# A change to a kernel

A Trainium2 kernel in Tile. Each change is traced through the code before it is run; then its result is given, and at the end why.

## The inputs

From the reference program:

~~~python
D_MODEL = 1024
BATCH = 1
SEQ = 1024
DEPTH = 1
CHUNK = 64
N_PAST_CHUNKS = 8
BAND = (N_PAST_CHUNKS + 1) * CHUNK
ATT_HEADS = 8
ATT_HEAD_DIM = 64
ATT_WIDTH = ATT_HEADS * ATT_HEAD_DIM
MAX_REL = 256
N_REL = 2 * MAX_REL + 1
DN_HEADS = 4
DN_HEAD_DIM = 128
DN_WIDTH = DN_HEADS * DN_HEAD_DIM
CONV_K = 4
D_FF = 4 * D_MODEL
EPS = 1e-6
SPLITS = [ATT_WIDTH, 2 * ATT_WIDTH, 3 * ATT_WIDTH,
          3 * ATT_WIDTH + 3 * DN_WIDTH,
          3 * ATT_WIDTH + 4 * DN_WIDTH,
          3 * ATT_WIDTH + 4 * DN_WIDTH + DN_HEADS]
IN_COLS = 3 * ATT_WIDTH + 4 * DN_WIDTH + 2 * DN_HEADS
kernel_name = "hymba_chunkattn_gdn_hybrid"
_drawn_inputs = setup_inputs
def setup_inputs(seed: int = 0) -> dict:
    key = jax.random.key(seed)
    ks = jax.random.split(key, 16)
    f32 = jnp.float32
    def nrm(k, shape, s):
        return jax.random.normal(k, shape, f32) * s
    x = nrm(ks[0], (BATCH, SEQ, D_MODEL), 1.0)
    mix_norm_gain = 1.0 + nrm(ks[1], (DEPTH, D_MODEL), 0.05)
    w_in = nrm(ks[2], (DEPTH, D_MODEL, IN_COLS), D_MODEL ** -0.5)
    att_q_gain = 1.0 + nrm(ks[3], (DEPTH, ATT_HEAD_DIM), 0.05)
    att_k_gain = 1.0 + nrm(ks[4], (DEPTH, ATT_HEAD_DIM), 0.05)
    rel_bias = nrm(ks[5], (DEPTH, ATT_HEADS, N_REL), 0.2)
    att_out_gain = 1.0 + nrm(ks[6], (DEPTH, ATT_WIDTH), 0.05)
    dn_conv_w = nrm(ks[7], (DEPTH, CONV_K, 3 * DN_WIDTH), CONV_K ** -0.5)
    dn_a_log = jnp.log(jax.random.uniform(ks[8], (DEPTH, DN_HEADS), f32, 1.0, 16.0))
    dt = jnp.exp(jax.random.uniform(ks[9], (DEPTH, DN_HEADS), f32,
                                    float(np.log(1e-3)), float(np.log(1e-1))))
    dn_dt_bias = dt + jnp.log(-jnp.expm1(-dt))
    dn_out_gain = 1.0 + nrm(ks[10], (DEPTH, DN_HEAD_DIM), 0.05)
    w_out = nrm(ks[11], (DEPTH, D_MODEL, D_MODEL), D_MODEL ** -0.5)
    ffn_norm_gain = 1.0 + nrm(ks[12], (DEPTH, D_MODEL), 0.05)
    w_ff1 = nrm(ks[13], (DEPTH, D_MODEL, D_FF), D_MODEL ** -0.5)
    w_ff2 = nrm(ks[14], (DEPTH, D_FF, D_MODEL), D_FF ** -0.5)
    return {"x": x, "mix_norm_gain": mix_norm_gain, "w_in": w_in,
            "att_q_gain": att_q_gain, "att_k_gain": att_k_gain, "rel_bias": rel_bias,
            "att_out_gain": att_out_gain, "dn_conv_w": dn_conv_w, "dn_a_log": dn_a_log,
            "dn_dt_bias": dn_dt_bias, "dn_out_gain": dn_out_gain, "w_out": w_out,
            "ffn_norm_gain": ffn_norm_gain, "w_ff1": w_ff1, "w_ff2": w_ff2}
def setup_inputs(seed=0):
    import zlib
    import numpy as np
    out = dict(_drawn_inputs(seed))
    spreads = {}
    factors = {'dn_out_gain': 2.783, 'att_k_gain': 2.688}
    for name, (base, spread) in spreads.items():
        noise = np.random.default_rng([zlib.crc32(name.encode()), seed]).standard_normal(out[name].shape)
        drawn = base * np.exp(spread * noise) if base else spread * noise
        out[name] = __import__('jax').numpy.asarray(drawn.astype(out[name].dtype))
    for name, factor in factors.items():
        out[name] = (out[name] * factor).astype(out[name].dtype)
    return out
~~~

## The kernel

This version passes the check below. Parts that the changes do not touch are left out, as marked.

~~~python
from contextlib import ExitStack
import concourse.bass as bass
import concourse.tile as tile
from concourse import bass_utils, mybir
from concourse.masks import make_identity
from concourse._compat import with_exitstack
F32 = mybir.dt.float32
F32R = mybir.dt.float32r
AF = mybir.ActivationFunctionType
ALU = mybir.AluOpType
AX = mybir.AxisListType
P = 128
SEQ = 1024
DM = 1024
NKT = DM // P
NT = SEQ // P
TH = 512
TPH = TH // P
ATT_H = 8
ATT_D = 64
MAX_REL = 256
DN_H = 4
CONV_K = 4
DFF = 4 * DM
FB = 512
EPS = 1e-6
NEG = -1.0e30
AQ, AK, AV = 0, 512, 1024
DQ, DK, DV = 1536, 2048, 2560
DG, DAB = 3072, 3584
WIN = 640
N_W = 10
ORDER = "OSMOSMFSOMOSMSL"
LATE = 2
EARLY = 5
RS = "a"
NV = 6
WV = 2.5
@with_exitstack
def hymba_kernel(
    ctx: ExitStack,
    tc: tile.TileContext,
    x: bass.AP,
    x_t: bass.AP,
    mix_gain: bass.AP,
    w_in: bass.AP,
    q_gain: bass.AP,
    k_gain: bass.AP,
    bias_win: bass.AP,
    att_gain: bass.AP,
    conv_w: bass.AP,
    a_log: bass.AP,
    dt_bias: bass.AP,
    dn_gain: bass.AP,
    w_out: bass.AP,
    ffn_gain: bass.AP,
    w_ff1: bass.AP,
    w_ff2: bass.AP,
    out: bass.AP,
):
    nc = tc.nc
    PS = bass.MemoryType.PSUM
    cpool = ctx.enter_context(tc.tile_pool(name="cpool", bufs=1))
    spool = ctx.enter_context(tc.tile_pool(name="spool", bufs=12))
    dram = ctx.enter_context(tc.tile_pool(name="dram", bufs=1, space=bass.MemoryType.DRAM))
    quarters = ctx.enter_context(tc.tile_pool(name="quarters", bufs=6))
    mixer = ctx.enter_context(ExitStack())
    slots = {"x": 2, "jq": 2, "jv": 2, "jg": 2, "raw": 2, "cv": 5, "pp": 7, "dk": 8, "wr": 3, "on": 2, "wh": N_W,
             "u": 24, "wl": N_W}
    pools = {tag: mixer.enter_context(tc.tile_pool(name="pool_" + tag, bufs=n)) for tag, n in slots.items()}
    mpool = mixer.enter_context(tc.tile_pool(name="mpool", bufs=1))
    ps_a = mixer.enter_context(tc.tile_pool(name="ps_a", bufs=3, space=PS))
    ps_t = mixer.enter_context(tc.tile_pool(name="ps_t", bufs=2, space=PS))
    ps_o = mixer.enter_context(tc.tile_pool(name="ps_o", bufs=1, space=PS))
    ps_d = mixer.enter_context(tc.tile_pool(name="ps_d", bufs=2, space=PS))
    def page(tag, name, dt=F32, w=512):
        return pools[tag].tile([P, w], dt, tag=tag, name=name, bufs=slots[tag])
    def quarter(name, dt=F32):
        return quarters.tile([P, 4 * 512], dt, tag="m", name=name, bufs=6)
    def q4(t):
        return t.rearrange("p (k c) -> p k c", k=4)
    def part(t, i):
        return t[:, i * 512:(i + 1) * 512]
    def small(st, name, n):
        return spool.tile([P, 16 if st == "t" else 8], F32, tag="sm" + st, name=name)[:, 0:n]
    def bank(pool, name):
        return pool.tile([P, 512], F32, tag="bk", name=name)
    def b4(ap):
        return ap.rearrange("p (a b) -> p a b", a=4)
    ident = cpool.tile([P, P], F32, name="ident")
    make_identity(nc, ident)
    tri_u = mpool.tile([P, P], F32, name="tri_u")
    tri_s = mpool.tile([P, P], F32, name="tri_s")
    ones = cpool.tile([P, P], F32, name="ones")
    nc.gpsimd.memset(ones, 1.0)
    for t, pat, cm, base in ((tri_u, 1, -1, 0), (tri_s, -1, 1, -1)):
        nc.gpsimd.affine_select(
            out=t, in_=ones, pattern=[[pat, P]], compare_op=ALU.is_ge,
            fill=0.0, base=base, channel_multiplier=cm,
        )
    tri_ur = mpool.tile([P, P], F32R, name="tri_ur")
    tri_sr = mpool.tile([P, P], F32R, name="tri_sr")
    nc.vector.tensor_copy(tri_ur, tri_u)
    nc.vector.tensor_copy(tri_sr, tri_s)
    mhalf = cpool.tile([P, 16], F32, name="mhalf")
    nc.gpsimd.memset(mhalf, -0.5)
    def rsqrt(st, ss, n, scale, eps, name, out=None):
        eng = nc.vector if st in RS else nc.gpsimd
        v = small(st, name + "_v", n)
        eng.tensor_scalar(v, ss, scale, eps, ALU.mult, ALU.add)
        y = small(st, name + "_y", n)
        nc.gpsimd.tensor_tensor(y, v, mhalf[:, 0:n], ALU.pow)
        t = small(st, name + "_t", n)
        r = small(st, name + "_r", n) if out is None else out
        eng.tensor_tensor(t, y, y, ALU.mult)
        if st in RS:
            nc.vector.scalar_tensor_tensor(t, t, -0.5, v, ALU.mult, ALU.mult)
            nc.vector.scalar_tensor_tensor(r, t, 1.5, y, ALU.add, ALU.mult)
            return r
        nc.gpsimd.tensor_tensor(t, t, v, ALU.mult)
        nc.gpsimd.tensor_scalar(t, t, -0.5, 1.5, ALU.mult, ALU.add)
        nc.gpsimd.tensor_tensor(r, y, t, ALU.mult)
        return r
    def split(src, hi, lo, hi_eng, lo_eng):
        if hi_eng is nc.scalar:
            nc.scalar.copy(hi, src)
        else:
            hi_eng.tensor_copy(hi, src)
        lo_eng.tensor_tensor(lo, src, hi.bitcast(F32), ALU.subtract)
    lo_turn = [0]
    def load_w(src, name, tags=("wh", "wl")):
        raw = page("wr", name + "_r")
        nc.sync.dma_start(out=raw, in_=src)
        hi = page(tags[0], name + "_h", F32R)
        lo = page(tags[1], name + "_l", F32R)
        lo_turn[0] += 1
        split(raw, hi, lo, nc.scalar, nc.gpsimd if lo_turn[0] % 2 else nc.vector)
        return hi, lo
    def mm3(ps, terms):
        n = 3 * len(terms)
        i = 0
        for (ah, al), (bh, bl) in terms:
            for a, b in ((ah, bh), (ah, bl), (al, bh)):
                nc.tensor.matmul(ps, a, b, start=(i == 0), stop=(i == n - 1))
                i += 1
    mgain = cpool.tile([P, NKT], F32, name="mgain")
    r_col = cpool.tile([P, NT], F32, name="r_col")
    r_row, w_dk, squares = [None, None], [], [[None, None], [None, None]]
    u_low = [quarter(f"ul1_{i}", F32R) for i in range(2)]
    u = [[(page("u", f"uh{hf}_{k}", F32R), part(u_low[k // 4], k % 4) if hf else page("u", f"ul{hf}_{k}", F32R))
          for k in range(NKT)] for hf in range(2)]
    def load_xt(hf, k):
        raw = page("dk", f"xt{hf}{k}")
        nc.sync.dma_start(out=raw, in_=x_t[k, :, hf * TH:(hf + 1) * TH])
        if not hf and not k:
            nc.sync.dma_start(out=mgain, in_=mix_gain)
        hi, lo = u[hf][k]
        nc.scalar.mul(hi, raw, mgain[:, k:k + 1])
        nc.vector.scalar_tensor_tensor(lo, raw, mgain[:, k:k + 1], hi.bitcast(F32), ALU.mult, ALU.subtract)
        acc = squares[hf][k % 2]
        if acc is None:
            squares[hf][k % 2] = acc = page("pp", f"xs{hf}{k}")
            nc.scalar.activation(acc, raw, AF.Square)
        else:
            nc.scalar.activation(raw, raw, AF.Square)
            (nc.gpsimd if k % 2 else nc.vector).tensor_tensor(acc, acc, raw, ALU.add)
    for k in range(NKT):
        w_dk.append(load_w(w_in[k * P:(k + 1) * P, DK:DK + 512], f"wdk_{k}"))
        load_xt(0, k)
    def row_load(src, w, name):
        t = mpool.tile([P, w], F32, name=name)
        nc.sync.dma_start(out=t, in_=src.partition_broadcast(P))
        return t
    fgain = cpool.tile([P, NKT], F32, name="fgain")
    nc.sync.dma_start(out=fgain, in_=ffn_gain)
    gqk = mpool.tile([P, 3], F32, name="gqk")
    for i, src in enumerate((q_gain, k_gain)):
        for r0 in (0, 64):
            nc.sync.dma_start(out=gqk[r0:r0 + 64, i:i + 1], in_=src)
    nc.vector.scalar_tensor_tensor(gqk[:, 2:3], gqk[:, 0:1], ATT_D ** -0.5, gqk[:, 1:2], ALU.mult, ALU.mult)
    again = mpool.tile([P, 4], F32, name="again")
    nc.sync.dma_start(out=again, in_=att_gain)
    dtb = row_load(dt_bias, DN_H, "dtb")
    nea = row_load(a_log, DN_H, "nea")
    nc.scalar.activation(nea, nea, AF.Exp)
    nc.vector.tensor_scalar(nea, nea, -1.0, None, ALU.mult)
    cw = mpool.tile([P, 12, CONV_K], F32, name="cw")
    nc.sync.dma_start(out=cw, in_=conv_w)
    nc.vector.tensor_scalar(cw, cw, 0.5, None, ALU.mult)
    dng = mpool.tile([P, 1], F32, name="dng")
    nc.sync.dma_start(out=dng, in_=dn_gain)
    wab = mpool.tile([P, NKT, 8], F32, name="wab")
    nc.sync.dma_start(out=wab, in_=w_in[:, DAB:DAB + 8].rearrange("(k p) c -> p k c", p=P))
    wab2 = mpool.tile([P, NKT, 16], F32R, name="wab2")
    split(wab, wab2[:, :, 0:8], wab2[:, :, 8:16], nc.scalar, nc.vector)
    state = [mpool.tile([P, 4, P], F32, name=f"state{i}") for i in range(2)]
    nc.gpsimd.memset(state[0], 0.0)
    q_dr = dram.tile([NT, 64, 2, 2, 512], F32, name="q_dr")
    k_dr = dram.tile([4, 2, P, SEQ], F32, name="k_dr")
    v_dr = dram.tile([NT, P, 512], F32, name="v_dr")
    dq_dr = dram.tile([NT, P, 4, P], F32, name="dq_dr")
    dv_dr = dram.tile([NT, P, 4, P], F32, name="dv_dr")
    dg_dr = dram.tile([NT, P, 4, P], F32, name="dg_dr")
    a_dr = dram.tile([NT, P, 512], F32, name="a_dr")
    x_dr = dram.tile([NT * 4, 32, 4, 32], F32, name="x_dr")
    y_dr = dram.tile([NT * 4, 32, 4, 32], F32, name="y_dr")
    kt_dr = dram.tile([NT, P, 512], F32, name="kt_dr")
    h_dr = dram.tile([2, 2, P, 4, TH], F32, name="h_dr")
    f_dr = dram.tile([DFF // P, P, SEQ], F32, name="f_dr")
    mix = [[None, None], [None, None]]
    def row_scales(squares, hf, name, col, row):
        ps = bank(ps_t, f"{name}col{hf}")
        for q in range(TPH):
            for i, acc in enumerate(squares):
                nc.tensor.matmul(ps[:, q:q + 1], acc[:, q * P:(q + 1) * P], ones[:, 0:1], start=(i == 0),
                                 stop=(i == len(squares) - 1))
        rsqrt("a", ps[:, 0:TPH], TPH, 1.0 / DM, EPS, f"{name}{hf}", col)
        ps = bank(ps_t, f"{name}row{hf}")
        for q in range(TPH):
            nc.tensor.matmul(ps[:, q * P:(q + 1) * P], col[:, q:q + 1].broadcast_to([P, P]), ident,
                             start=True, stop=True)
        nc.scalar.copy(row, ps)
    def interleave(*gens, until=None):
        done = [0.0] * len(gens)
        live = set(range(len(gens)))
        while live:
            i = min(live, key=lambda k: done[k])
            g, w = gens[i]
            try:
                done[i] += next(g) / w
            except StopIteration:
                live.discard(i)
                if i == until:
                    return
    def load_block(col, name):
        return [load_w(w_in[k * P:(k + 1) * P, col:col + 512], f"{name}_{k}") for k in range(NKT)]
    def proj_T(u, w, ct, name):
        ps = bank(ps_a, name)
        s = slice(ct * P, (ct + 1) * P)
        mm3(ps, [((w[k][0][:, s], w[k][1][:, s]), u[k]) for k in range(NKT)])
        return ps
    def proj_N(u, w, t, name):
        ps = bank(ps_a, name)
        s = slice(t * P, (t + 1) * P)
        mm3(ps, [((u[k][0][:, s], u[k][1][:, s]), w[k]) for k in range(NKT)])
        return ps
    def silu2(y, dst, name):
        th = page("cv", name + "_th")
        nc.scalar.activation(th, y, AF.Tanh)
        nc.vector.scalar_tensor_tensor(dst, th, 1.0, y, ALU.add, ALU.mult)
    def spill(dst, hf, ct, src):
        nc.sync.dma_start(out=dst[4 * hf:4 * hf + 4, :, ct, :].rearrange("c p t -> p c t"), in_=b4(src))
    def first_proj(hf, pools):
        ps = [bank(p, f"dk{hf}{ct}_ps") for ct, p in enumerate(pools)]
        for k in range(NKT):
            (ah, al), (bh, bl) = w_dk[k], u[hf][k]
            for ct in range(len(ps)):
                s = slice(ct * P, (ct + 1) * P)
                for m, (a, b) in enumerate(((ah, bh), (ah, bl), (al, bh))):
                    nc.tensor.matmul(ps[ct], a[:, s], b, start=(k + m == 0), stop=(k == NKT - 1 and m == 2))
        return ps
    def delta_proj(u, col, base, name, dst, res=None, w=None, first=None):
        w = w or load_block(col, f"w{name}")
        tl = mpool.tile([P, 4, 3], F32, name=f"tl{name}")
# ... lines 265 to 296 left out
    def gate_proj(u):
        w = load_block(DG, "wg")
        for hf in range(2):
            for ct in range(4):
                n = f"g{hf}{ct}"
                ps = proj_T(u[hf], w, ct, n + "_ps")
                y = page("cv", n + "_y")
                nc.vector.scalar_tensor_tensor(y, ps, 0.5, r_row[hf], ALU.mult, ALU.mult)
                silu2(y, y, n)
                spill(dg_dr, hf, ct, y)
                yield 5200
    def ab_proj(u):
# ... lines 309 to 320 left out
        def s3(ap):
            return ap.rearrange("p (t c) -> p t c", c=4)
        lo, hi, a, b, m, g, e = (mpool.tile([P, 32], F32, name=f"ab_{k}") for k in ("lo", "hi", "a", "b", "m", "g", "e"))
# ... lines 324 to 335 left out
        beta = mpool.tile([P, 32], F32, name="beta")
# ... lines 337 to 342 left out
        edec = mpool.tile([P, 3, 32], F32, name="edec")
        nc.scalar.activation(edec.rearrange("p a b -> p (a b)"), dps[:, 0:96], AF.Exp)
        br, br2, nbr, ned = (mpool.tile([P, 32], F32, name=k) for k in ("br", "br2", "nbr", "ned"))
        nc.vector.tensor_scalar(ned, edec[:, 0, :], -1.0, None, ALU.mult)
        gh = mpool.tile([P, 32], F32R, name="gh")
        gl = mpool.tile([P, 32], F32, name="gl")
# ... lines 349 to 351 left out
    mark = mpool.tile([P, 1], F32, name="mark")
    def att_proj(u, col, kind):
        w = load_block(col, f"wa{kind}")
        for t in range(NT):
            n = f"a{kind}{t}"
            ps = proj_N(u[t // TPH], w, t % TPH, n + "_ps")
            if kind == "v":
                vs = page("raw", n + "_s", w=516)[:, 0:512]
                nc.scalar.mul(vs, ps, r_col[:, t:t + 1])
                nc.sync.dma_start(out=v_dr[t], in_=vs)
                if t == NV - 1:
                    nc.gpsimd.tensor_copy(mark, vs[:, 0:1])
                yield 5200
# ... lines 365 to 379 left out
            hi = page("on", n + "_h", F32R)
            lo = page("dk", n + "_l", F32R)
            if kind == "q":
                nc.scalar.mul(hi, tp, gqk[:, 2:3])
# ... lines 384 to 399 left out
    def bc_mask(m):
        return m.unsqueeze(1).broadcast_to([P, 4, P])
    def bc_row(s):
        return s.unsqueeze(2).broadcast_to([P, 4, P])
    def four(ps, lhs, rhs):
        for h in range(4):
            hs = slice(h * P, (h + 1) * P)
            nc.tensor.matmul(ps[:, hs], lhs(h, hs), rhs(h, hs), start=True, stop=True)
    def four_t(ps, src):
        for h in range(4):
            nc.tensor.transpose(ps[:, h * P:(h + 1) * P], src(h), ident)
    def head(t):
        return lambda h: t[:, h * P:(h + 1) * P]
    def decay(tag, n, ab, h4, msk, lhs, eng):
        g1 = page(tag, n + "g1", F32R)
        g2 = page(tag, n + "g2", F32R)
        eng.tensor_tensor(b4(g1), bc_mask(msk), bc_row(ab["gh"][:, h4]), ALU.mult)
        nc.gpsimd.tensor_tensor(b4(g2), bc_mask(msk), bc_row(ab["gl"][:, h4]), ALU.mult)
        dp = bank(ps_d, n + "d")
        nc.tensor.matmul(dp, lhs, g1, start=True, stop=False)
        nc.tensor.matmul(dp, lhs, g2, start=False, stop=True)
        L = page(tag, n)
        nc.scalar.activation(L, dp, AF.Exp)
        return L
    last_delta = [None]
    def sumsq(sq, st, tp, n):
        last_delta[0] = nc.scalar.activation(sq, tp, AF.Square).ins
        ss = small(st, n + "_ss", 4)
        nc.vector.tensor_reduce(ss, b4(sq), AX.X, ALU.add)
        return ss
    def delta_prep(kT, ab):
        for c in range(NT):
# ... lines 432 to 440 left out
            L = decay("pp", n + "_L", ab, h4, tri_s, tri_ur, nc.vector)
# ... lines 442 to 449 left out
            A = page("pp", n + "_A")
# ... lines 451 to 483 left out
    def delta_merge(c, res):
        n = f"m{c}"
        Ap, Yp, s1 = (page("pp", n + k) for k in ("_ab", "_yb", "_s1"))
        A, Y = b4(Ap), b4(Yp)
        X = s1[:, 384:512].rearrange("p (h e) -> p h e", h=4)
# ... lines 489 to 493 left out
        for b in range(4):
            bs = slice(32 * b, 32 * b + 32)
            nc.gpsimd.tensor_copy(Y[bs, :, bs], Yc[bs])
        yield 0
        p1 = bank(ps_d, n + "_p1")
        for c0 in (0, 64):
            for h in range(4):
                nc.tensor.matmul(p1[c0:c0 + 32, 32 * h:32 * h + 32], A[c0:c0 + 64, h, c0:c0 + 32],
                                 Y[c0:c0 + 64, h, c0 + 32:c0 + 64], start=True, stop=True)
            nc.scalar.copy(s1[c0:c0 + 32, 0:128], p1[c0:c0 + 32, 0:128])
        yield 500
        p2 = bank(ps_d, n + "_p2")
        for c0 in (0, 64):
            cs = slice(c0, c0 + 32)
            for h in range(4):
                hs = slice(32 * h, 32 * h + 32)
                nc.tensor.matmul(p2[cs, hs], X[cs, h, :], s1[cs, hs], start=True, stop=True)
            nc.scalar.mul(Y[cs, :, c0 + 32:c0 + 64], p2[cs, 0:128].rearrange("p (h e) -> p h e", h=4), -1.0)
        yield 500
        tp = bank(ps_d, n + "_tp")
        for h in range(4):
            nc.tensor.transpose(tp[0:64, h * 64:h * 64 + 64], Y[0:64, h, 0:64], ident[0:64, 0:64])
        for h in range(4):
            nc.tensor.matmul(tp[0:64, 256 + h * 64:320 + h * 64], A[64:128, h, 0:64], Y[64:128, h, 64:128],
                             start=True, stop=True)
        x1 = s1
        nc.scalar.copy(x1[0:64, :], tp[0:64, :])
        yield 700
        p4 = bank(ps_d, n + "_p4")
        for h in range(4):
            hs = slice(h * 64, h * 64 + 64)
            nc.tensor.matmul(p4[0:64, hs], x1[0:64, hs], x1[0:64, 256 + h * 64:320 + h * 64],
                             start=True, stop=True)
        nc.scalar.mul(Y[0:64, :, 64:128], p4[0:64, 0:256].rearrange("p (h e) -> p h e", h=4), -1.0)
        res[c] = Yp
        yield 400
    def delta_state(c, ab, kTs, Ys, D):
        n = f"c{c}"
        T = "dk" if c < EARLY else "wh" if c + 1 < NT else "jv"
        h4 = slice(4 * c, 4 * c + 4)
        kT = kTs[c]
        S, S2 = state[c % 2], state[(c + 1) % 2]
        dq, dv, dg = (page(k, f"{n}_{k}") for k in ("jq", "jv", "jg"))
        for t, src in ((dq, dq_dr), (dv, dv_dr), (dg, dg_dr)):
            nc.sync.dma_start(out=b4(t), in_=src[c])
        ktail = page("cv", n + "_kt")
        nc.sync.dma_start(out=ktail, in_=kt_dr[c])
        tp = bank(ps_d, n + "_tpv")
        four_t(tp, head(dv))
        rr = dv
        nc.vector.tensor_tensor(b4(rr), b4(tp), bc_row(ab["br"][:, h4]), ALU.mult)
        yield 500
        pk = bank(ps_d, n + "_pk")
        four(pk, lambda h, hs: kT[:, hs], lambda h, hs: S[:, h, :])
        for h in range(4):
            hs = slice(h * P, (h + 1) * P)
            nc.vector.scalar_tensor_tensor(
                rr[:, hs], pk[:, hs], ab["nbr"][:, 4 * c + h:4 * c + h + 1], rr[:, hs],
                ALU.mult, ALU.add)
        yield 900
        pvn = bank(ps_d, n + "_pv")
        Y = Ys.pop(c)
        four(pvn, lambda h, hs: Y[:, hs], lambda h, hs: rr[:, hs])
        vn = page(T, n + "_vn")
        nc.scalar.copy(vn, pvn)
        yield 900
        pq = bank(ps_d, n + "_pq")
        four(pq, lambda h, hs: dq[:, hs], lambda h, hs: S[:, h, :])
        o = page("cv", n + "_o")
        nc.vector.tensor_tensor(b4(o), b4(pq), bc_row(ab["edec"][:, 0, h4]), ALU.mult)
        yield 900
        pS = bank(ps_d, n + "_pS")
        four(pS, lambda h, hs: ktail[:, hs], lambda h, hs: vn[:, hs])
        for h in range(4):
            nc.vector.scalar_tensor_tensor(
                S2[:, h, :], S[:, h, :], ab["edec"][:, 2, 4 * c + h:4 * c + h + 1],
                pS[:, h * P:(h + 1) * P], ALU.mult, ALU.add)
        D[c] = dq, dg, vn, o
        yield 900
    def delta_out(c, ab, kTs, D):
        n = f"c{c}"
        T = "dk" if c < EARLY else "wh" if c + 1 < NT else "cv"
        h4 = slice(4 * c, 4 * c + 4)
        kT = kTs[c]
        dq, dg, vn, o = D.pop(c)
        Lt = decay(T, n + "_Lt", ab, h4, tri_u, tri_sr, nc.gpsimd)
        yield 450
        tp = bank(ps_d, n + "_tpq")
        four_t(tp, head(dq))
        nq = rsqrt("c", sumsq(tp, "c", tp, n + "q"), 4, 1.0, EPS, n + "q")
        qs = small("c", n + "_qs", 4)
        nc.gpsimd.tensor_scalar(qs, nq, P ** -0.5, None, ALU.mult)
        q2 = small("c", n + "_q2", 4)
        nc.gpsimd.tensor_tensor(q2, qs, qs, ALU.mult)
        yield 500
        mp = bank(ps_d, n + "_mt")
        four(mp, lambda h, hs: kT[:, hs], lambda h, hs: dq[:, hs])
        att = page(T, n + "_att")
        nc.vector.tensor_tensor(att, mp, Lt, ALU.mult)
        nc.gpsimd.tensor_tensor(b4(att), b4(att), bc_mask(tri_u), ALU.mult)
        yield 900
        po = bank(ps_d, n + "_po")
        four(po, lambda h, hs: att[:, hs], lambda h, hs: vn[:, hs])
        nc.vector.tensor_tensor(o, o, po, ALU.add)
        ss = sumsq(po, "c", o, n)
        nc.gpsimd.tensor_tensor(ss, ss, q2, ALU.mult)
        f = rsqrt("c", ss, 4, 1.0 / P, EPS, n)
        nc.gpsimd.tensor_tensor(f, f, qs, ALU.mult)
        nc.gpsimd.tensor_tensor(b4(o), b4(o), bc_row(f), ALU.mult)
        D[c] = o, dg
        yield 900
    def delta_fin(c, D):
        n = f"c{c}"
        o, dg = D.pop(c)
        tp = bank(ps_d, n + "_tpo")
        four_t(tp, head(o))
        if c % TPH == 0:
            mix[c // TPH][1] = quarter(f"mixd{c // TPH}")
        nc.vector.scalar_tensor_tensor(q4(mix[c // TPH][1])[:, :, (c % TPH) * P:(c % TPH + 1) * P], b4(tp), dng,
                                       b4(dg), ALU.mult, ALU.mult)
        yield 500
    def delta_all(ab, kTs):
        Ys, D = {}, {}
        merge = delta_merge(0, Ys)
        yield from merge
        merge = delta_merge(1, Ys)
        for c in range(NT + LATE):
            gens = dict(S=delta_state(c, ab, kTs, Ys, D) if c < NT else iter(()),
                        O=delta_out(c - 1, ab, kTs, D) if 0 < c <= NT else iter(()),
                        F=delta_fin(c - LATE, D) if c >= LATE else iter(()), M=merge)
            merge = delta_merge(c + 2, Ys) if c + 2 < NT else iter(())
            gens["L"] = merge
            for k in ORDER:
                cost = next(gens[k], None)
                if cost is not None:
                    yield cost
            for k in "SOFM":
                yield from gens[k]
    def attention():
        def bias_page(tag, name):
            b = page(tag, name)
            nc.gpsimd.tensor_copy(b[:, 0:1], mark)
            return b
        def load_new(g):
            for i in range(2):
                b = bias_page("u" if g else "on", f"biasn{g}{i}")
                h = 4 * g + 2 * i
                b2 = b.rearrange("p (a b) -> p a b", a=2)
                nc.sync.dma_start(out=b2, in_=bias_win[h:h + 2, :, 384:640].rearrange("h p c -> p h c"))
                nc.gpsimd.memset(b2[0:64, :, 192:256], NEG)
                new[g].append(b)
        def load_old(g):
            for i in range(4):
                b = bias_page("u", f"biaso{g}{i}")
                nc.sync.dma_start(out=b[:, 0:384], in_=bias_win[4 * g + i, :, 0:384])
                nc.gpsimd.memset(b[64:128, 0:64], NEG)
                old[g].append(b)
        def load_keys(g, hf):
            for i in range(4):
                h = 4 * g + i
                tag = (("dk", "dk"), ("dk", "wl")) if not g else (("u", "wl"), ("dk", "dk"))
                k = page(tag[hf][i // 2], f"ks{g}{hf}{i}", F32R)
                nc.sync.dma_start(out=k.bitcast(F32), in_=k_dr[h // 2, h % 2, :, TH * hf:TH * hf + TH])
                keys[g][hf].append(k)
        def load_values(ts):
            for t in ts:
                tl = page("dk" if t < 2 else "wl", f"vt{t}")
                nc.gpsimd.tensor_copy(tl[:, 0:1], mark)
                nc.sync.dma_start(out=tl, in_=v_dr[t])
                vt.append(tl)
        def load_rest():
            load_old(0)
            load_values((2, 3))
            load_keys(0, 1)
            load_values(range(4, NT))
            load_keys(1, 0)
            load_keys(1, 1)
        keys, old, new, vt = [[[], []], [[], []]], [[], []], [[], []], []
        load_keys(0, 0)
        load_new(0)
        load_values((0, 1))
        yield 0
        tiles, outs = {}, {}
        def start(g, t):
            n = f"t{g}{t}"
            T = dict(n=n, k0=max(0, t - 4))
            T["kb"] = max(0, t - 1)
            q = page("x", n + "_q", F32R, w=DM)
            qf = q.bitcast(F32)
            for r0 in (0, 64):
                nc.sync.dma_start(out=qf[r0:r0 + 64].rearrange("p (m c) -> p m c", m=2), in_=q_dr[t, :, :, g, :])
            T["q"] = q
            T["sums"] = small("t", n + "_sum", 8)
            T["nm"] = small("t", n + "_nm", 8)
            T["s"] = {}
            tiles[g, t] = T
        def product(g, T, i, bk, off, ka, kb):
            q = T["q"]
            cost = 0
            for hf in range(2):
                a, b = max(ka, 4 * hf), min(kb, 4 * hf + 4)
                if a >= b:
                    continue
                k = keys[g][hf][i]
                o = bk[:, off + (a - ka) * P:off + (b - ka) * P]
                c = slice((a - 4 * hf) * P, (b - 4 * hf) * P)
                nc.tensor.matmul(o, q[:, i * P:(i + 1) * P], k[:, c], start=True, stop=False)
                nc.tensor.matmul(o, q[:, 512 + i * P:512 + (i + 1) * P], k[:, c], start=False, stop=True)
                cost += max(214, (b - a) * 107)
            return cost
        def score(g, t, pp):
            T = tiles[g, t]
            n, k0, kb, nm = (T[k] for k in ("n", "k0", "kb", "nm"))
            wa, wb = (kb - k0) * P, (t + 1 - kb) * P
            cost = 0
            bk = bank(ps_a, f"{n}_sb{pp}")
            sb = page("u" if g or t > 1 else "wr", f"{n}_pb{pp}")
            for e in range(2):
                i = 2 * pp + e
                c = slice(e * 256 + 256 - wb, e * 256 + 256)
                cost += product(g, T, i, bk, c.start, kb, t + 1)
                nc.vector.tensor_tensor_reduce(sb[:, c], bk[:, c], new[g][pp][:, c], -1.0, 3.0e38,
                                               ALU.add, ALU.min, nm[:, 4 + i:5 + i])
            sa = [None, None]
            if wa:
                for e in range(2):
                    i = 2 * pp + e
                    bk = bank(ps_a, f"{n}_sa{i}")
                    cost += product(g, T, i, bk, 0, k0, kb)
                    sa[e] = page("u", f"{n}_pa{i}")
                    nc.vector.tensor_tensor_reduce(sa[e][:, 0:wa], bk[:, 0:wa], old[g][i][:, 384 - wa:384], -1.0,
                                                   nm[:, 4 + i:5 + i], ALU.add, ALU.min, nm[:, i:i + 1])
            for e in range(2):
                i = 2 * pp + e
                c = slice(e * 256 + 256 - wb, e * 256 + 256)
                m = nm[:, i:i + 1] if wa else nm[:, 4 + i:5 + i]
                nc.scalar.activation(sb[:, c], sb[:, c], AF.Exp, bias=m, scale=-1.0,
                                     accum_out=T["sums"][:, 4 + i:5 + i])
                if wa:
                    nc.scalar.activation(sa[e][:, 0:wa], sa[e][:, 0:wa], AF.Exp, bias=m, scale=-1.0,
                                         accum_out=T["sums"][:, i:i + 1])
            T["s"][pp] = sa, sb
            return cost
        def value(g, t, pp):
            T = tiles[g, t]
            n, k0, kb = (T[k] for k in ("n", "k0", "kb"))
            na, nb = kb - k0, t + 1 - kb
            if pp == 0:
                T["po"] = bank(ps_o, n + "_o")
            po = T["po"]
            sa, sb = T["s"].pop(pp)
            T["spare"] = sb
            tp = bank(ps_t, f"{n}_tpb{pp}")
            for e in range(2):
                for j in range(nb):
                    c = e * 256 + 256 - (nb - j) * P
                    nc.tensor.transpose(tp[:, c:c + P], sb[:, c:c + P], ident)
            tb = page("raw", f"{n}_tb{pp}", w=516)
            w3 = [t_[:, 0:512].rearrange("p (a b) -> p a b", a=2)[:, :, 256 - nb * P:256] for t_ in (tb, tp)]
            nc.scalar.copy(*w3)
            ta = [None, None]
            if na:
                for e in range(2):
                    i = 2 * pp + e
                    tp = bank(ps_t, f"{n}_tpa{i}")
                    for j in range(na):
                        js = slice(j * P, (j + 1) * P)
                        nc.tensor.transpose(tp[:, js], sa[e][:, js], ident)
                    ta[e] = page("u", f"{n}_ta{i}")
                    if e:
                        nc.vector.tensor_copy(ta[e][:, 0:na * P], tp[:, 0:na * P])
                    else:
                        nc.scalar.copy(ta[e][:, 0:na * P], tp[:, 0:na * P])
            for j in range(na + nb):
                for e in range(2):
                    h = 4 * g + 2 * pp + e
                    c = j * P if j < na else e * 256 + 256 - (na + nb - j) * P
                    nc.tensor.matmul(po[64 * e:64 * e + 64, pp * P:(pp + 1) * P], vt[k0 + j][:, 64 * h:64 * h + 64],
                                     (ta[e] if j < na else tb)[:, c:c + P], start=(j == 0), stop=(j == na + nb - 1))
            return (na + nb) * 650
        def finish(g, t):
            T = tiles.pop((g, t))
            n, sums, po = (T[k] for k in ("n", "sums", "po"))
            tot = small("t", n + "_tot", 4)
            if T["kb"] > T["k0"]:
                nc.vector.tensor_tensor(tot, sums[:, 0:4], sums[:, 4:8], ALU.add)
                nc.vector.reciprocal(tot, tot)
            else:
                nc.vector.reciprocal(tot, sums[:, 4:8])
            if not g:
                if t % TPH == 0:
                    on = quarter(n + "_on")
                    outs.update((t + i, part(on, i)) for i in range(TPH))
            o = outs[t]
            ot = T["spare"][:, 0:256]
            nc.scalar.copy(ot, po[:, 0:256])
            po = bank(ps_t, n + "_on")
            for pp in range(2):
                nc.tensor.transpose(po[:, pp * P:(pp + 1) * P], ot[:, pp * P:(pp + 1) * P], ident)
            nc.vector.tensor_tensor(o[:, g * 256:g * 256 + 256].rearrange("p (h d) -> p h d", d=ATT_D),
                                    po[:, 0:256].rearrange("p (h d) -> p h d", d=ATT_D),
                                    tot.unsqueeze(2).broadcast_to([P, 4, ATT_D]), ALU.mult)
            if g:
                ss = small("t", n + "_oss", 1)
                nc.scalar.activation(po, o, AF.Square, accum_out=ss)
                r = rsqrt("t", ss, 1, 1.0 / 512, EPS, n)
                nc.vector.tensor_scalar(o, o, r, None, ALU.mult)
            return 0
        def turn(t):
            o = outs.pop(t)
            tp = bank(ps_t, f"t{t}_tpo")
            four_t(tp, head(o))
            if t % TPH == 0:
                mix[t // TPH][0] = quarter(f"mixa{t // TPH}")
            nc.vector.tensor_tensor(q4(mix[t // TPH][0])[:, :, (t % TPH) * P:(t % TPH + 1) * P], b4(tp),
                                    bc_row(again), ALU.mult)
            return 500
        units = [(g, t, pp) for g in range(2) for t in range(NT) for pp in range(2)]
        lag, late = 1, 2
        for i in range(len(units) + lag + late):
            if i < len(units):
                g, t, pp = units[i]
                if pp == 0:
                    start(g, t)
                    if (g, t) == (0, 2):
                        load_rest()
                    if (g, t) == (0, 6):
                        load_new(1)
                        load_old(1)
                yield score(g, t, pp)
            if lag <= i < len(units) + lag:
                g, t, pp = units[i - lag]
                yield value(g, t, pp)
                if pp:
                    yield finish(g, t)
            if i >= lag + late:
                g, t, pp = units[i - lag - late]
                if g and pp:
                    yield turn(t)
    def out_proj():
        order = (4, 5, 6, 7, 0, 1, 2, 3)
        w, parts, R = [], [], {}
        def weights(j):
            w.append([None] * NKT)
            for k in order:
                w[j][k] = load_w(w_out[k * P:(k + 1) * P, j * 512:(j + 1) * 512], f"wo{j}_{k}",
                                 (("wh", "u"), ("u", "wl"))[j])
        def mixed(hf):
            parts.append([None] * NKT)
            low = [quarter(f"ml1{b}", F32R) for b in range(2)] if hf else None
            for k in order:
                src = part(mix[hf][k // 4], k % 4)
                hi = page("u" if hf else ("pp", "cv")[k // 4], f"mh{hf}{k}", F32R)
                lo = part(low[k // 4], k % 4) if hf else page("dk", f"ml{hf}{k}", F32R)
                split(src, hi, lo, nc.scalar, nc.vector)
                parts[hf][k] = hi, lo
        def rows(j, hf, acc):
            R[j, hf] = r = quarter(f"h{j}{hf}")
            for i in range(4):
                n = f"op{j}{hf}{i}"
                s = slice(i * P, (i + 1) * P)
                xt = page("wr", n + "_x")
                nc.sync.dma_start(out=xt, in_=x_t[4 * j + i, :, hf * TH:(hf + 1) * TH])
                ps = bank(ps_a, n)
                mm3(ps, [((w[j][k][0][:, s], w[j][k][1][:, s]), parts[hf][k]) for k in order])
                nc.vector.tensor_tensor(part(r, i), ps, xt, ALU.add)
                if i == 0 and acc is None:
                    acc = page("on", n + "_q")
                    nc.scalar.activation(acc, part(r, i), AF.Square)
                else:
                    sq = page("wh", n + "_q")
                    nc.scalar.activation(sq, part(r, i), AF.Square)
                    nc.gpsimd.tensor_tensor(acc, acc, sq, ALU.add)
            nc.sync.dma_start(out=h_dr[j, hf], in_=q4(r))
            return acc
        def norm(hf, acc, js):
            row = page("on", f"hr{hf}")
            row_scales([acc], hf, "h", r_col[:, TPH * hf:TPH * hf + TPH], row)
            for j in js:
                for i in range(4):
                    r = part(R[j, hf], i)
                    nc.vector.scalar_tensor_tensor(r, r, fgain[:, 4 * j + i:4 * j + i + 1], row, ALU.mult, ALU.mult)
        weights(0)
        with tc.issue_after(last_delta[0]):
            mixed(0)
        acc = rows(0, 0, None)
        weights(1)
        acc = rows(1, 0, acc)
        norm(0, acc, (0, 1))
        mixed(1)
        acc = rows(1, 1, None)
        acc = rows(0, 1, acc)
        norm(1, acc, (0, 1))
        return dict(b11=R[0, 0], b21=R[1, 0], b12=R[0, 1], b22=R[1, 1])
    def wide(t, i):
        return t[:, i * 1024:(i + 1) * 1024]
    def two(t):
        return t.rearrange("p (k c) -> p k c", k=2)
    def ff1(R, psw, pools):
        B = {}
        count = [0]
        def page2(tag, name, dt=F32):
            pool, n = pools[tag]
            return pool.tile([P, 1024], dt, tag=tag, name=name, bufs=n)
        def parts(src, name):
            count[0] += 1
            late = count[0] % 3 == 0
            hi = page2("h2" if late else "h", name + "_h", F32R)
            lo = page2("l2" if late else "l", name + "_l", F32R)
            split(src, hi, lo, nc.scalar, nc.vector)
            return hi, lo
        def uop(key):
            if key in B:
                return B[key]
            a, b, src = {"b11": (None, None, "b11"), "b21": (None, None, "b21"), "t1": ("b12", "b11", "b11"),
                         "t2": ("b22", "b11", "b11"), "b22": (None, None, "b22"), "t3": ("b22", "b12", "b12"),
                         "t4": ("b11", "b21", "b21")}[key]
            B[key] = []
            for i in range(2):
                t = wide(R[src], i)
                if a:
                    nc.vector.tensor_tensor(t, wide(R[a], i), wide(R[b], i), ALU.subtract)
                hi = page2("u" + key, f"{key}h{i}", F32R)
                lo = page2("u" + key, f"{key}l{i}", F32R)
                split(t, hi, lo, nc.scalar, nc.gpsimd if key in ("b21", "b22") else nc.vector)
                B[key] += [(part(hi, k), part(lo, k)) for k in range(2)]
            return B[key]
        def block(sb):
            def lw(tag, name, kh, c):
                t = page2(tag, f"{name}_{sb}")
                c0 = sb * FB + c * 256
                nc.sync.dma_start(out=t.rearrange("p (k c) -> p k c", k=4),
                                  in_=w_ff1[kh * 512:(kh + 1) * 512, c0:c0 + 256].rearrange("(k p) c -> p k c", p=P))
                return t
            first = "w" if sb else "w0"
            a11 = lw(first, "wa11", 0, 0)
            a12 = lw(first, "wa12", 1, 0)
            if sb > 1:
                a21, a22 = lw("w", "wa21", 0, 1), lw("w", "wa22", 1, 1)
            yy = quarter(f"yy{sb}")
            y1, y5 = wide(yy, 0), wide(yy, 1)
            def product(name, src, key):
                n = f"{name}_{sb}"
                ps = psw.tile([P, 1024], F32, tag="bk", name=n)
                ah, al = parts(src, n + "a")
                bop = uop(key)
                for k in range(4):
                    bh, bl = bop[k]
                    for q in range(2):
                        s = slice(k * 256 + q * P, k * 256 + (q + 1) * P)
                        for m, (l, r) in enumerate(((ah, bh), (ah, bl), (al, bh))):
                            nc.tensor.matmul(part(ps, q), l[:, s], r, start=(k + m == 0), stop=(k == 3 and m == 2))
                return ps
            def emit(t, fh, th):
                nc.scalar.activation(t, t, AF.Relu)
                nc.scalar.activation(t, t, AF.Square)
                nc.scalar.dma_start(out=f_dr[sb * 4 + fh * 2:sb * 4 + fh * 2 + 2, :, th * TH:(th + 1) * TH].rearrange(
                    "q p t -> p q t"), in_=two(t))
            ps = product("q1", a11, "b11")
            nc.scalar.copy(y1, ps)
            yield
            ps = product("q2", a12, "b21")
            zz = None
            if sb > 1:
                zz = quarter(f"zz{sb}")
            z11 = wide(zz, 0) if zz is not None else page2("ut4", f"z11_{sb}")
            nc.vector.tensor_tensor(z11, y1, ps, ALU.add)
            emit(z11, 0, 0)
            yield
            if sb <= 1:
                a21, a22 = lw("w", "wa21", 0, 1), lw("w", "wa22", 1, 1)
            s1 = page2("w", f"ws1_{sb}")
            nc.vector.tensor_tensor(s1, a21, a22, ALU.add)
            ps = product("q5", s1, "t1")
            nc.scalar.copy(y5, ps)
            nc.vector.tensor_tensor(s1, s1, a11, ALU.subtract)
            ps = product("q6", s1, "t2")
            nc.vector.tensor_tensor(y1, y1, ps, ALU.add)
            nc.vector.tensor_tensor(y5, y5, y1, ALU.add)
            nc.vector.tensor_tensor(a12, a12, s1, ALU.subtract)
            ps = product("q3", a12, "b22")
            z12 = wide(zz, 1) if zz is not None else page2("ut4", f"z12_{sb}")
            nc.vector.tensor_tensor(z12, y5, ps, ALU.add)
            emit(z12, 0, 1)
            nc.vector.tensor_tensor(a21, a11, a21, ALU.subtract)
            ps = product("q7", a21, "t3")
# ... lines 980 to 992 left out
    def ff2(psw, pools):
        NK = 4
        y = {i: quarter(f"y{i}") for i in (1, 2, 3, 4, 5, 6)}
        def page2(tag, name, dt=F32):
            pool, n = pools[tag]
            return pool.tile([P, 1024], dt, tag=tag, name=name, bufs=n)
# ... lines 999 to 1006 left out
        def product(name, prep):
            t = "AB"[side[0]]
            side[0] ^= 1
            ps = [psw.tile([P, 1024], F32, tag="bk", name=f"{name}{m}") for m in range(2)]
# ... lines 1011 to 1025 left out
        def store(x, j, hf):
            for m in range(2):
                nc.sync.dma_start(out=out[0, (4 * j + 2 * m) * P:(4 * j + 2 * m + 2) * P, hf * TH:(hf + 1) * TH].rearrange(
                    "(q p) t -> p q t", p=P), in_=two(x[m]))
# ... lines 1030 to 1033 left out
            def ld(tag, name, src):
                t = page2(tag, f"{name}_{kb}")
                nc.sync.dma_start(out=two(t), in_=src)
                return t
            def fq(tag, name, k, hf):
                return [ld(tag, f"{name}{i}", f_dr[k + 2 * i:k + 2 * i + 2, :, hf * TH:(hf + 1) * TH].rearrange(
                    "q p t -> p q t")) for i in range(2)]
            def wq(tag, name, k, j):
                return [ld(tag, f"{name}{i}", w_ff2[(k + 2 * i) * P:(k + 2 * i + 2) * P, j * 512:(j + 1) * 512].rearrange(
                    "(q p) c -> p q c", p=P)) for i in range(2)]
# ... lines 1044 to 1048 left out
            def accumulate(i, ps, op=ALU.add):
                for m in range(2):
                    if kb == 0 and i in (1, 6, 7):
                        nc.scalar.copy(y[i][m], ps[m])
                    else:
                        nc.vector.tensor_tensor(y[i][m], y[i][m], ps[m], op)
            def merge(eng, i, z):
                for m in range(2):
                    eng.tensor_tensor(y[i][m], y[i][m], y[z][m], ALU.add)
            tt = nc.vector.tensor_tensor
            def prep5(i):
                s1.append(page2("s1", f"s1{i}_{kb}"))
                tt(s1[i], a21[i], a22[i], ALU.add)
                tt(b11[i], b12[i], b11[i], ALU.subtract)
                return s1[i], b11[i]
            def prep3(i):
                tt(s1[i], s1[i], a11[i], ALU.subtract)
                tt(a12[i], a12[i], s1[i], ALU.subtract)
                return a12[i], b22[i]
            def prep6(i):
                tt(b11[i], b22[i], b11[i], ALU.subtract)
                return s1[i], b11[i]
            def prep7(i):
                tt(a21[i], a11[i], a21[i], ALU.subtract)
                tt(b12[i], b22[i], b12[i], ALU.subtract)
                return a21[i], b12[i]
            def prep4(i):
                tt(b21[i], b11[i], b21[i], ALU.subtract)
                return a22[i], b21[i]
# ... lines 1078 to 1099 left out
    def ffn(R):
        with ExitStack() as st:
            psw = st.enter_context(tc.tile_pool(name="psw", bufs=4, space=PS, reuse_waits="tile"))
            def stage(st, name, sizes):
                made = {}
                for tag, n in sizes.items():
                    p = st.enter_context(tc.tile_pool(name=f"{name}_{tag}", bufs=n, reuse_waits="tile"))
                    made[tag] = p, n
                return made
# ... lines 1109 to 1112 left out
    def first_steps(gen, n):
        for _ in range(n):
            yield next(gen)
    def chained(*gens):
        for g in gens:
            yield from g
# ... lines 1119 to 1126 left out
    row_scales(squares[1], 1, "r", r_col[:, 4:8], r_row[1])
    for _ in delta_proj(u, DK, 4, "dk", None, kT, w_dk, first):
        pass
    ab = ab_proj(u)
    values = att_proj(u, AV, "v")
    delta = chained(delta_prep(kT, ab), delta_all(ab, kT))
    interleave(
        (chained(delta_proj(u, DQ, 0, "dq", dq_dr), delta_proj(u, DV, 8, "dv", dv_dr), gate_proj(u),
                 att_proj(u, AK, "k"), att_proj(u, AQ, "q"), first_steps(values, NV)), 1.0),
        (delta, 0.4), until=0)
    interleave((attention(), 1.0), (delta, 2.0), (values, WV))
    R = out_proj()
    mixer.close()
    ffn(R)
_INS = ["x", "x_t", "mix_norm_gain", "w_in", "att_q_gain", "att_k_gain", "rel_bias", "att_out_gain",
        "dn_conv_w", "dn_a_log", "dn_dt_bias", "dn_out_gain", "w_out", "ffn_norm_gain",
        "w_ff1", "w_ff2"]
_OUTS = [((1, 1024, 1024), "float32")]
# ... lines 1145 to 1162 left out
def kernel(**inputs):
# ... lines 1164 to 1170 left out
    for name in _INS:
        a = _np.ascontiguousarray(_layout(name, _np.asarray(inputs["x" if name == "x_t" else name])))
        arrays[f"in_{name}_dram"] = a
        args.append(nc.dram_tensor(f"in_{name}_dram", a.shape, _mybir.dt.from_np(a.dtype), kind="ExternalInput").ap())
    for i, (shape, dtype) in enumerate(_OUTS):
        dt = _mybir.dt.from_np(_np.dtype(dtype))
        args.append(nc.dram_tensor(f"out_{i}_dram", shape, dt, kind="ExternalOutput").ap())
# ... lines 1178 to 1183 left out
~~~

## The check

Each version is built for the chip and then run in the instruction-level simulator with its race detector on. The run must end, and the outputs must be finite and agree with the reference within bounds. A version can fail by a data race, a semaphore race, a deadlock, NaN or inf, wrong values, a read of memory that it has not written, or a refusal by the build. The simulator fills memory that was never written with NaN and refuses most reads of bytes that still belong to an earlier tile. Tile gives a tile its slot at its first write; tiles of one tag take their slots in the order in which the code first writes them, while other ready work may be reordered; a deadlock over slots is found when the kernel is built. The race detector takes semaphore waits and drains, with what follows from them, as order. Queue order serves between TensorE's matmuls and transposes, except in the row-tile case below; on another engine it does not order a compute instruction's write after an earlier compute instruction's read, whatever the distance. It also counts as data races, when nothing orders them, two engines on one PSUM bank and 32-partition quadrant, reads included; two matmuls from different row tiles of one tiling mode into one bank and quadrant; and two Pool instructions in which different Q7 cores both read or both write the same 16 partitions, the cores being counted from each operand's start partition. A wait on an engine's compute instruction covers its earlier compute instructions. Most reads of SBUF or PSUM bytes last written under another tensor's name are refused, padding included.

## Change 1, to the kernel above

~~~diff
--- before.py
+++ after.py
@@ -34,7 +34,7 @@
 LATE = 2
 EARLY = 5
 RS = "a"
-NV = 6
+NV = 4
 WV = 2.5
 @with_exitstack
 def hymba_kernel(
@@ -651,7 +651,7 @@
         def load_keys(g, hf):
             for i in range(4):
                 h = 4 * g + i
-                tag = (("dk", "dk"), ("dk", "wl")) if not g else (("u", "wl"), ("dk", "dk"))
+                tag = (("u", "u"), ("dk", "wl")) if not g else (("dk", "wl"), ("dk", "dk"))
                 k = page(tag[hf][i // 2], f"ks{g}{hf}{i}", F32R)
                 nc.sync.dma_start(out=k.bitcast(F32), in_=k_dr[h // 2, h % 2, :, TH * hf:TH * hf + TH])
                 keys[g][hf].append(k)
~~~

### Trace

1. The hunks.
- `NV` 6 to 4: `first_steps(values, NV)` traces four value tiles in the first interleave, tiles 4 to 7 go to the second. `mark` is written at t = 3 from `vs[:, 0:1]`. Touches tags "raw", "u", "wh", "wl", `ps_a`, `v_dr`.
- `load_keys`, `tag[hf][i // 2]`: ks00{0..3} move from "dk" to "u". ks10{0,1} move from "u" to "dk". The rest keep their tags. Shape and dtype are unchanged.

2. Is `mark` written before it is read? The fourth `next` runs t = 3, and the copy into `mark` precedes `yield 5200`. It is traced in the first interleave, ahead of `bias_page`. Closed.

3. Are the key loads legal and fed? `nc.sync.dma_start(out=k.bitcast(F32), ...)` fills the whole [128, 512] page, F32 to F32, no cast. The `k_dr` stores lie in the left-out part of `att_proj`, called for "k" in the first chain.

4. Trace order of the second interleave, with weights attention 1.0, delta 2.0, values 2.5; one value step costs 5200/2.5 = 2080.
- Attention first: `load_keys(0, 0)`, `load_new(0)`, `load_values((0, 1))`, `yield 0`.
- v4 is traced at 0, v5 at 2080, v6 at 4160, v7 at 6240; the generator ends at 8320.
- Attention costs: score(0,0,·) = 2×214 = 428, value 650; score(0,1,·) = 428, value 1300.
- i=0: 428. i=1: 856, 1506. i=2: 1934, 2584. i=3: 3012, 4312. i=4 begins at 4312 with `start(0, 2)` and `load_rest()`.
- By then v4, v5 and v6 (4160 < 4312) are traced; v7 is not. With NV = 6, v6 came at 0 and v7 at 2080, both before `load_rest`.

5. Does `load_rest` read a `v_dr` tile not yet stored? `load_values(range(4, NT))` issues `dma_start(out=tl, in_=v_dr[t])` for t = 4..7. The only printed writer is `dma_start(out=v_dr[t], in_=vs)`. The store of `v_dr[7]` is traced at 6240, after the load at 4312. The load of vt7 has no earlier writer, so the later store waits behind it as write after read, and vt7 gets unwritten DRAM. This is a certain fault if the kernel builds.

6. Do the four new "u" keys find slots? The pool has 24. `u` takes 16 pages for hf 0 (hi and lo) and 8 for hf 1 (lo sits in `u_low`): 24, full. `proj_N(u[t // TPH], ...)` reads u[0] last at t = 3, inside the first interleave, so 16 slots come free. u[1] holds 8 until v7. The keys fit.

7. "u" pressure before v7. Keys 4 plus `load_old(0)` 4 plus u[1] 8 leaves 8. score(0,2,0) takes sb and two sa: 3, reaching 4312+856 = 5168. value(0,1,1) reaches 6468, so v7 is traced before attention's next step. No shortage in "u".

8. "wl" has `N_W` = 10 slots. `load_block(AV)` holds 8 lo pages until the matmuls of v7, each reading every `w[k]`. Two slots remain. `load_rest` asks in order for vt2, vt3, ks012, ks013, vt4..vt7, ks102, ks103. vt2 and vt3 take the free two; ks012 onward wait for the v7 matmuls. Those need only `w`, u[1] and a `ps_a` bank; they do not need the waiting loads. The store of `v_dr[7]` does wait for the vt7 load, which gets a slot once the eight lo pages are released: ks012, ks013, vt4..7, ks102, ks103 are exactly 8.

9. Is that a cycle? v7's bank follows score(0,2,0)'s three banks in tag order; that score needs keys[0][0], `old[0]`, `new[0]` and q, none in "wl". The chain v7 matmuls, release, vt7 load, `v_dr[7]` store, release of `vs` is linear. `vs` holds one of 2 "raw" slots until that store; value's `tb` uses the other. Tile may move ready work ahead of the stalled loads, so the sync queue need not block.

10. "dk" has 8 slots. Before: ks00 4, vt0/1, ks010/1 fill it, and ks11 waits for all g = 0 scores. After: vt0/1, ks010/1, ks100/1, ks110..1 fill it; ks112/3 wait for ks010/1, freed after score(0,7,·). Those pages are taken at `load_rest` rather than late, so a delta "dk" page (`c < EARLY`) alive or traced near it could block. A delta page traced after ks113 waits for a release, as before. Attention g = 0 needs ks010/1, which come early in tag order. How far delta has come depends on left-out lines (`delta_proj`, `delta_prep`).

11. Weighing. No printed slot cycle was found, though "wl" and "dk" are tight and a build deadlock would come first. The read of `v_dr[7]` before its store is certain on every schedule. The forecast is a read of unwritten DRAM at the vt7 load; it may instead surface as NaN in the value matmuls of tile 7.

Verdict before the run: it reads memory that it has not written, or goes out of bounds (chance of passing: 5 in 100).

### Result

The version produced NaN or inf.

~~~text
NonfiniteError: v_dr_293 has 65536 nan elements, 100%
~~~

## Trying a fix

Step 5, on step 4's order, found it: `v_dr_293` is `v_dr`, and 65536 = 128 × 512 elements is one whole tile, `v_dr[7]`, loaded before its store is traced. `NV = 4` set it off. A repair must trace v7 before 4312 and keep `NV`; `WV` does so.

~~~diff
--- before.py
+++ after.py
@@ -36,5 +36,5 @@
 RS = "a"
 NV = 4
-WV = 2.5
+WV = 4.0
 @with_exitstack
 def hymba_kernel(
~~~

A value step now counts 5200/4 = 1300, so v7 is traced at 3900, after attention reaches 4312 and before `load_rest`. Every `v_dr` load then follows its store. Attention and delta keep their mutual order, and the failing version already built with it. The eight "wl" weight pages are now last read before `load_rest` asks for slots. The remaining risk is a second fault that the NaN hid, or a shifted tag order in "raw" or `ps_a`. Chance of passing: 88 in 100.

The patched version passed the check.

The pass confirms that, with `WV = 4.0`, the store of `v_dr[7]` is traced before its load; the patched version was not run on a chip. It cures the fault and keeps both hunks, giving up only the old pace of the value steps. "A repair must trace v7 before 4312" is too strong: calling `load_values(range(4, NT))` later would restore the order too.

## Why change 1 failed

`interleave` sets trace order by accumulated cost divided by weight, and Tile orders a read only after writers already traced. The load `dma_start(out=tl, in_=v_dr[t])` must be traced after the store `dma_start(out=v_dr[t], in_=vs)`. Before the change, `NV = 6` left only two value steps, the last due at 2080.

A chip would be harmed too: `vt7` would hold leftover DRAM bytes, which the value matmuls for t = 7 consume.

The trace in hindsight. Steps 4 and 5 decided it, and their figures hold on a recount.

The runs settle the slot doubts of steps 8 to 10: the failing version built, and the patched version passed, so "wl", "dk" and "raw" closed no cycle. The first run also settles the alternative in step 11, since the NaN was reported on `v_dr` itself, not in later matmuls. The verdict had the right fault under another heading: the simulator fills never-written memory with NaN, and this read of unwritten DRAM as F32 failed as NaN and not as a refused read. The trace named no second fault, and none showed in the patched version.

Step 3 rested on the left-out `k_dr` stores, and step 10 on the left-out `delta_proj` and `delta_prep`. Step 9's claim that the sync queue need not block was a guess about scheduling. Step 10's "ks11 waits for all g = 0 scores" is too broad: before the change ks000, ks001, ks010 and ks011 were all "dk" pages that only `pp = 0` reads, so score(0,7,0) already frees four slots.

To carry over. When a change moves steps between interleaved generators or alters their costs or weights, add up the yielded costs, each divided by its generator's weight. Check that every write to a tile, such as a store into a DRAM staging tile, is traced before the read that needs it, the last tile above all.
